# A change to a kernel

A Trainium2 kernel in Tile for eight cores. Each change is traced through the code before it is run; then its result is given, and at the end why.

## The inputs

From the reference program:

~~~python
D_MODEL = 2048
BATCH = 1
SEQ = 1024
DEPTH = 1
MIX_WIDTH = D_MODEL
DA_HEADS = 8
DA_HEAD_DIM = 64
DA_WIDTH = DA_HEADS * 2 * DA_HEAD_DIM
GDN_HEADS = 8
GDN_HEAD_DIM = 128
GDN_WIDTH = GDN_HEADS * GDN_HEAD_DIM
CONV_K = 4
GDN_CHUNK = 64
Q_BLOCK = 128
REL_BUCKETS = 32
REL_MAX_DIST = 128
RMS_EPS = 1e-6
NEG_INF = -1e30
IN_COLS = 4 * DA_WIDTH + 4 * GDN_WIDTH + 2 * GDN_HEADS
kernel_name = "hymba_diffattn_gdn_hybrid"
_drawn_inputs = setup_float32
def setup_float32(seed: int = 0) -> dict:
    key = jax.random.key(0)
    ks = jax.random.split(key, 16)
    f32 = jnp.float32
    x = jax.random.normal(ks[0], (BATCH, SEQ, D_MODEL), f32)
    norm_w = 1.0 + 0.02 * jax.random.normal(ks[1], (DEPTH, D_MODEL), f32)
    w_in = jax.random.normal(ks[2], (DEPTH, D_MODEL, IN_COLS), f32) * (D_MODEL ** -0.5)
    w_out = jax.random.normal(ks[3], (DEPTH, MIX_WIDTH, D_MODEL), f32) * (MIX_WIDTH ** -0.5)
    lambda_q1 = 0.1 * jax.random.normal(ks[4], (DEPTH, DA_HEAD_DIM), f32)
    lambda_k1 = 0.1 * jax.random.normal(ks[5], (DEPTH, DA_HEAD_DIM), f32)
    lambda_q2 = 0.1 * jax.random.normal(ks[6], (DEPTH, DA_HEAD_DIM), f32)
    lambda_k2 = 0.1 * jax.random.normal(ks[7], (DEPTH, DA_HEAD_DIM), f32)
    da_subln_w = 1.0 + 0.02 * jax.random.normal(ks[8], (DEPTH, 2 * DA_HEAD_DIM), f32)
    rel_bias = 0.5 * jax.random.normal(ks[9], (REL_BUCKETS, DA_HEADS), f32)
    conv_w = jax.random.normal(ks[10], (DEPTH, CONV_K, 3 * GDN_WIDTH), f32) * (CONV_K ** -0.5)
    a_log = jnp.log(jax.random.uniform(ks[11], (DEPTH, GDN_HEADS), f32, 1.0, 16.0))
    dt_bias = 0.1 * jax.random.normal(ks[12], (DEPTH, GDN_HEADS), f32)
    gdn_norm_w = 1.0 + 0.02 * jax.random.normal(ks[13], (DEPTH, GDN_HEAD_DIM), f32)
    final_norm_w = 1.0 + 0.02 * jax.random.normal(ks[14], (D_MODEL,), f32)
    return {"x": x, "norm_w": norm_w, "w_in": w_in, "w_out": w_out,
            "lambda_q1": lambda_q1, "lambda_k1": lambda_k1, "lambda_q2": lambda_q2, "lambda_k2": lambda_k2,
            "da_subln_w": da_subln_w, "rel_bias": rel_bias, "conv_w": conv_w, "a_log": a_log,
            "dt_bias": dt_bias, "gdn_norm_w": gdn_norm_w, "final_norm_w": final_norm_w}
def setup_float32(seed=0):
    import zlib
    import numpy as np
    out = dict(_drawn_inputs(seed))
    spreads = {}
    factors = {'norm_w': 3.085,
     'lambda_k1': 5.876,
     'lambda_q2': 6.25,
     'da_subln_w': 8.0,
     'dt_bias': 8.0,
     'gdn_norm_w': 8.0,
     'final_norm_w': 2.785}
    for name, (base, spread) in spreads.items():
        noise = np.random.default_rng([zlib.crc32(name.encode()), seed]).standard_normal(out[name].shape)
        drawn = base * np.exp(spread * noise) if base else spread * noise
        out[name] = __import__('jax').numpy.asarray(drawn.astype(out[name].dtype))
    for name, factor in factors.items():
        out[name] = (out[name] * factor).astype(out[name].dtype)
    return out
def setup_inputs():
    return {k: jnp.asarray(v).astype(jnp.bfloat16) for k, v in setup_float32(0).items()}
~~~

## The kernel

This version passes the check below. Parts that the changes do not touch are left out, as marked.

~~~python
import math
import numpy as np
import ml_dtypes
# ... lines 4 to 10 stand in the diff
ACT = mybir.ActivationFunctionType
AX = mybir.AxisListType
T = 1024
D = 2048
KT = 16
NB = 8
EPS = 1e-6
# ... lines 18 to 24 stand in the diff
        "w_out": (None, None, CORES),
        "rel_bias": (None, CORES),
        "a_log": (None, CORES),
        "dt_bias": (None, CORES),
        "final_norm_w": (CORES,),
    }
def _bucket(n):
    n = np.maximum(n, 0)
    large = 16 + (np.log(np.maximum(n, 16).astype(np.float32) / np.float32(16)) / np.float32(math.log(128 / 16)) * np.float32(16)).astype(np.int32)
    large = np.minimum(large, 31)
    return np.where(n < 16, n, large)
def _consts():
    p = np.arange(128)
    ident = np.eye(128, dtype=np.float32)
# ... lines 39 to 53 left out
def kernel(tc, ins, outs):
# ... lines 55 to 57 left out
    w_out = ins["w_out"][0, :, :]
# ... lines 59 to 61 left out
    cb_d = nc.inline_tensor(cb_np, name="cb_const")
    oh_d = nc.inline_tensor(oh_np, name="oh_const")
    rb_d = nc.dram_tensor("rb_scratch", [1, 1152], BF)
    pid = nc.partition_id()
    import contextlib
    es = contextlib.ExitStack()
    with es:
        const = es.enter_context(tc.sbuf_pool(name="const", bufs=1))
        big = es.enter_context(tc.sbuf_pool(name="big", bufs=1))
        wk = es.enter_context(tc.sbuf_pool(name="wk", bufs=2))
        pst = es.enter_context(tc.psum_pool(name="pst", bufs=2))
        ees = contextlib.ExitStack()
        early = ees.enter_context(tc.sbuf_pool(name="early", bufs=1))
        wv = w_in.rearrange("(k p) c -> p k c", p=128)
        xv = x.rearrange("(b p) d -> p b d", p=128)
        wg = early.tile([128, KT, 384], BF, name="wg")
# ... lines 78 to 112 stand in the diff
        nc.scalar.dma_start(out=vrow[29:30, :], in_=ins["gdn_norm_w"][:, :])
        nc.scalar.dma_start(out=cf[:], in_=cf_d[:, :])
        lamv = const.tile([128, 4, 64], BF, name="lamv")
        for i, n in enumerate(("lambda_q1", "lambda_k1", "lambda_q2", "lambda_k2")):
            nc.scalar.dma_start(out=lamv[:, i, :], in_=ins[n][0:1, :].to_broadcast([128, 64]))
        ad = const.tile([128, 2], BF, name="ad")
        nc.scalar.dma_start(out=ad[:, 0:1], in_=ins["a_log"][:, :].to_broadcast([128, 1]))
        nc.scalar.dma_start(out=ad[:, 1:2], in_=ins["dt_bias"][:, :].to_broadcast([128, 1]))
        fw = const.tile([128, 256], BF, name="fw")
        nc.scalar.dma_start(out=fw[:], in_=ins["final_norm_w"][:].unsqueeze(0).to_broadcast([128, 256]))
        rbt = const.tile([33, 1], BF, name="rbt")
        nc.vector.memset(rbt[:], MASKED)
# ... lines 125 to 174 stand in the diff
            nc.vector.tensor_tensor_reduce(lj[:], lamv[:, 2 * i, :], lamv[:, 2 * i + 1, :], 1.0, 0.0, ALU.mult, ALU.add, lam[:, i:i + 1])
        nc.scalar.activation(lam[:, 0:2], lam[:, 0:2], ACT.Exp)
        nc.vector.tensor_tensor(lam[:, 2:3], lam[:, 1:2], lam[:, 0:1], ALU.subtract)
        nc.vector.tensor_scalar(lam[:, 2:3], lam[:, 2:3], -LAMBDA_INIT, None, ALU.add)
        rbrow = const.tile([1, 1152], BF, name="rbrow")
        for c in range(3):
            rps = pst.tile([1, 384], F32, name="rps", tag="t")
            nc.tensor.matmul(rps[:], lhsT=rbt[:], rhs=oht[:, c * 384:(c + 1) * 384], start=True, stop=True)
            nc.scalar.copy(rbrow[:, c * 384:(c + 1) * 384], rps[:])
        nc.sync.dma_start(out=rb_d[:, :], in_=rbrow[:])
        biast = big.tile([128, T], BF, name="biast")
        src = rb_d[:, :]
        biasr = early.tile([128, T], BF, name="biasr")
        nc.sync.dma_start(out=biasr[:], in_=bass.AP(src.tensor, 0, [[1, 128], [1, T]]))
        for h in range(2):
# ... lines 190 to 204 stand in the diff
        beta = const.tile([128, NB], F32, name="beta")
        sp = const.tile([128, 4, NB], F32, name="sp")
        gdec = const.tile([128, NB], F32, name="gdec")
        nc.scalar.activation(ea[:], ad[:, 0:1], ACT.Exp)
        nc.scalar.activation(beta[:], ab[:, :, 0], ACT.Exp, scale=-1.0)
        nc.vector.tensor_scalar(beta[:], beta[:], 1.0, None, ALU.add)
        nc.vector.reciprocal(beta[:], beta[:])
        nc.vector.tensor_scalar(sp[:, 0, :], ab[:, :, 1], dtb[:], None, ALU.add)
        nc.vector.tensor_scalar(sp[:, 1, :], sp[:, 0, :], 0.0, None, ALU.max)
        nc.scalar.activation(sp[:, 2, :], sp[:, 0, :], ACT.Abs)
        nc.scalar.activation(sp[:, 2, :], sp[:, 2, :], ACT.Exp, scale=-1.0)
        nc.scalar.activation(sp[:, 3, :], sp[:, 2, :], ACT.Ln, bias=1.0)
        nc.vector.tensor_tensor(gdec[:], sp[:, 1, :], sp[:, 3, :], ALU.add)
# ... lines 218 to 251 stand in the diff
                nc.tensor.matmul(gr_ps[:, c, :], lhsT=onesf, rhs=gu[:], start=True, stop=True)
            nc.vector.tensor_copy(glast[:, h * 4:h * 4 + 4], gr_ps[:, :, 127])
            md = early.tile([128, 4, 128], F32, name="md")
            nc.vector.tensor_tensor(md[:], causal.unsqueeze(1).to_broadcast([128, 4, 128]), gr_ps[:], ALU.subtract)
            nc.scalar.activation(eG[:, h * 4:h * 4 + 4, :], gr_ps[:], ACT.Exp)
            for c in range(4):
                nc.scalar.activation(Dm[:, h * 4 + c, :], md[:, c, :], ACT.Exp, bias=gcol[:, h * 4 + c:h * 4 + c + 1])
        expg = const.tile([128, NB], F32, name="expg")
        egl = const.tile([128, NB], F32, name="egl")
        kdf = const.tile([128, NB], F32, name="kdf")
        bge = const.tile([128, NB], F32, name="bge")
        nc.scalar.activation(expg[:], gcol[:], ACT.Exp)
        nc.scalar.activation(egl[:], glast[:], ACT.Exp)
# ... lines 265 to 270 stand in the diff
        for nm, i, sc in (("k", 1, rqk[:, 1, :]), ("q", 0, rqk[:, 0, :]), ("v", 2, beta[:])):
            tp = pst.tile([128, NB, 128], BF, name="tpk", tag="t")
            for c in range(NB):
                nc.tensor.transpose(tp[:, c, :], qkvs[i][:, c * 128:(c + 1) * 128], ident)
            o = big.tile([128, NB, 128], BF, name=f"tok_{nm}")
            nc.vector.tensor_tensor(o[:], tp[:], bcn(sc), ALU.mult)
            tok[nm] = o
        kh, qh, vb = tok["k"], tok["q"], tok["v"]
        hT = {}
        for nm in ("k", "q"):
            tp = pst.tile([128, NB, 128], BF, name="tph", tag="t")
            for c in range(NB):
                nc.tensor.transpose(tp[:, c, :], tok[nm][:, c, :], ident)
            o = big.tile([128, NB, 128], BF, name=f"hT_{nm}")
            nc.scalar.copy(o[:], tp[:])
# ... lines 286 to 299 stand in the diff
            def gp(dt=F32):
# ... lines 301 to 308 stand in the diff
                    nc.tensor.matmul(ps[:, c, :], lhsT=lhs[:, c, :], rhs=rhs[:, c, :], start=True, stop=True)
                return ps
            def tr4(a):
                ps = gp(BF)
                for c in range(4):
                    nc.tensor.transpose(ps[:, c, :], a[:, c, :], ident)
                return ps
            def ev(nm, ps, eng):
                o = st(nm)
                if eng == "a":
                    nc.scalar.copy(o[:], ps[:])
                else:
                    nc.vector.tensor_copy(o[:], ps[:])
                return o
            def evadd(nm, ps, a):
                o = st(nm)
                nc.vector.tensor_tensor(o[:], ps[:], a[:], ALU.add)
# ... lines 326 to 332 stand in the diff
            for i, c in enumerate(cs):
                nc.tensor.matmul(kk[:, i, :], lhsT=khT[:, c, :], rhs=khT[:, c, :], start=True, stop=True)
            N = st("N")
            for i, c in enumerate(cs):
                nc.vector.scalar_tensor_tensor(N[:, i, :], kk[:, i, :], nbeta[:, c:c + 1], Dm[:, c, :], ALU.mult, ALU.mult)
            for i, c in enumerate(cs):
                nc.tensor.matmul(qk[:, i, :], lhsT=qhT[:, c, :], rhs=khT[:, c, :], start=True, stop=True)
            qkm = st("qkm")
            nc.vector.tensor_tensor(qkm[:], qk[:], Dm[:, g * 4:g * 4 + 4, :], ALU.mult)
            qkt_ps = tr4(qkm)
            nc.scalar.copy(qkT[:, g * 4:g * 4 + 4, :], qkt_ps[:])
            NT = ev("NT", tr4(N), "a")
            N0, N0T = mask("N0", N, masks[0]), mask("N0T", NT, masksT[0])
            NlT = [None] + [mask(f"N{l}T", NT, masksT[l]) for l in (1, 2, 3)]
            idb = ident.unsqueeze(1).to_broadcast([128, 4, 128])
            Y = st("Y0")
            nc.vector.tensor_tensor(Y[:], N0T[:], idb, ALU.add)
            P, PT = N0, N0T
            for lv in range(3):
# ... lines 352 to 356 left out
                Y = evadd("Y", mm4(P, Y), Y)
            X = ev("X", tr4(Y), "a")
            for l in (1, 2, 3):
                C = ev("C", mm4(NlT[l], X), "a")
                if l < 3:
                    Xn = evadd("Xn", mm4(Y, C), X)
                    Y = evadd("Y", mm4(C, Y), Y)
                    X = Xn
                else:
                    ps = mm4(C, Y)
                    nc.vector.tensor_tensor(YT[:, g * 4:g * 4 + 4, :], ps[:], Y[:], ALU.add)
            ps = gp()
            for i, c in enumerate(cs):
                nc.tensor.matmul(ps[:, i, :], lhsT=kbg[:, c, :], rhs=YT[:, c, :], start=True, stop=True)
            nc.scalar.mul(nwT[:, g * 4:g * 4 + 4, :], ps[:], -1.0)
        qT = big.tile([128, T], BF, name="qT")
        kTt = big.tile([128, T], BF, name="kTt")
        for s, dst in ((0, qT), (1, kTt)):
# ... lines 375 to 392 stand in the diff
            nc.scalar.activation(th[:], ps[:, 128:384], ACT.Tanh, scale=hr[:, b:b + 1])
            gzt = big.tile([128, 256], BF, name=f"gz{b}")
# ... lines 395 to 410 stand in the diff
            nc.gpsimd.tensor_scalar(s1[:, 0:1], s1[:, 0:1], 1.0 / 128, EPS, ALU.mult, ALU.add)
            nc.gpsimd.tensor_tensor(s1[:, 1:2], s1[:, 0:1], neghalf[:, 0:1], ALU.pow)
            nc.gpsimd.tensor_tensor(s1[:, 1:2], s1[:, 1:2], hr[:, b:b + 1], ALU.mult)
            og = wk.tile([128, 128], BF, name="og")
# ... lines 415 to 514 stand in the diff
~~~

## The check

Each version is built for the chip and then run in the instruction-level simulator with its race detector on. The run must end, and the outputs must be finite and agree with the reference within bounds. A version can fail by a data race, a semaphore race, a deadlock, NaN or inf, wrong values, a read of memory that it has not written, or a refusal by the build. The simulator fills memory that was never written with NaN and refuses most reads of bytes that still belong to an earlier tile. Tile gives a tile its slot at its first write; tiles of one tag take their slots in the order in which the code first writes them, while other ready work may be reordered; a deadlock over slots is found when the kernel is built. The race detector takes semaphore waits and drains, with what follows from them, as order. Queue order serves between TensorE's matmuls and transposes, except in the row-tile case below; on another engine it does not order a compute instruction's write after an earlier compute instruction's read, whatever the distance. It also counts as data races, when nothing orders them, two engines on one PSUM bank and 32-partition quadrant, reads included; two matmuls from different row tiles of one tiling mode into one bank and quadrant; and two Pool instructions in which different Q7 cores both read or both write the same 16 partitions, the cores being counted from each operand's start partition. A wait on an engine's compute instruction covers its earlier compute instructions. Most reads of SBUF or PSUM bytes last written under another tensor's name are refused, padding included.

## Change 1, to the kernel above

~~~diff
--- before.py
+++ after.py
@@ -4,7 +4,6 @@
 import concourse.bass as bass
 import concourse.tile as tile
 from concourse import mybir
-from concourse.kernels.custom_comms.mesh import tile_mesh_allgather_device
 BF = mybir.dt.bfloat16
 F32 = mybir.dt.float32
 ALU = mybir.AluOpType
@@ -18,7 +17,9 @@
 LAMBDA_INIT = 0.8 - 0.6 * math.exp(-0.3 * 0)
 CORES = ("core_a", "core_b", "hbm")
 GROUPS = [list(range(8))]
-NPIECE = 4
+KL = 4
+NXP = (16 - KL) // 4
+PIECES = [(0, 1), (2, 3), (4, 5), (6,), (7,)]
 MASKED = -1e30
 def input_shard_spec():
     return {
@@ -78,35 +79,45 @@
         wqk = early.tile([128, KT, 256], BF, name="wqk")
         wx = big.tile([128, KT, 384], BF, name="wx")
         wab = early.tile([128, KT, 16], BF, name="wab")
-        xT = [big.tile([128, T], BF, name=f"xT{k}") for k in range(KT)]
-        def wsec(dst, col, sec, k0, k1):
-            nc.sync.dma_start(out=dst[:, k0:k1, col * 128:(col + 1) * 128], in_=wv[:, k0:k1, bass.ds(pid * 128 + sec * 1024, 128)])
+        xT = [big.tile([128, T], BF, name=f"xT{k}") for k in range(KL)]
+        xg = [big.tile([128, 8, 4, 128], BF, name=f"xg{j}") for j in range(NXP)]
+        xo = early.tile([128, D], BF, name="xo")
+        xTo = early.tile([128, KT, 128], BF, name="xTo")
+        def xrhs(kt, h):
+            if kt < KL:
+                return xT[kt][:, h * 512:(h + 1) * 512].rearrange("p (a b) -> p a b", a=4)
+            return xg[(kt - KL) // 4][:, h * 4:(h + 1) * 4, (kt - KL) % 4, :]
+        def xblk(kt, b):
+            if kt < KL:
+                return xT[kt][:, b * 128:(b + 1) * 128]
+            return xg[(kt - KL) // 4][:, b, (kt - KL) % 4, :]
+        def wsec(dst, col, sec, k0, k1, eng=None):
+            (eng or nc.sync).dma_start(out=dst[:, k0:k1, col * 128:(col + 1) * 128], in_=wv[:, k0:k1, bass.ds(pid * 128 + sec * 1024, 128)])
         cb = const.tile([128, 11 * 128], BF, name="cb")
         ident = cb[:, 0:128]
         onesb = cb[:, 128:256]
         masks = [cb[:, 256 + i * 128:384 + i * 128] for i in range(4)]
+        masksT = [cb[:, 768 + i * 128:896 + i * 128] for i in range(4)]
         flip = cb[:, 1280:1408]
-        masksT = [cb[:, 768 + i * 128:896 + i * 128] for i in range(4)]
         cf = const.tile([128, 512], F32, name="cf")
         identf, upperf, onesf, causal = (cf[:, i * 128:(i + 1) * 128] for i in range(4))
-        nc.scalar.dma_start(out=cb[:], in_=cb_d[:, :])
+        nc.sync.dma_start(out=xo[:], in_=x[bass.ds(pid * 128, 128), :])
+        nc.scalar.dma_start(out=cb[:, 0:128], in_=cb_d[:, 0:128])
         vrow = const.tile([32, 128], BF, name="vrow")
         nc.vector.memset(vrow[:], 0.0)
         nc.scalar.dma_start(out=vrow[0:16, :], in_=ins["norm_w"][0, :].rearrange("(k p) -> k p", p=128))
         xps = []
-        for kp in range(8):
-            xp = early.tile([128, NB, 256], BF, name="xp", bufs=4)
+        for kp in range(KL // 2):
+            xp = early.tile([128, NB, 256], BF, name="xp", bufs=KL // 2)
             nc.sync.dma_start(out=xp[:], in_=xv[:, :, kp * 256:(kp + 1) * 256])
             xps.append(xp)
-            if kp % 2 == 0:
-                for s in range(3):
-                    wsec(wg, s, 4 + s, kp * 2, kp * 2 + 4)
-        nc.sync.dma_start(out=wab[:], in_=wv[:, :, 8192:8208])
-        for s in range(2):
-            wsec(wqk, s, s, 0, KT)
-        wsec(wx, 0, 2, 0, KT)
-        wsec(wx, 1, 3, 0, KT)
-        wsec(wx, 2, 7, 0, KT)
+            for s in range(3):
+                wsec(wg, s, 4 + s, kp * 2, kp * 2 + 2)
+        nc.scalar.dma_start(out=cb[:, 128:], in_=cb_d[:, 128:])
+        nc.scalar.dma_start(out=wab[:], in_=wv[:, :, 8192:8208])
+        for k0 in range(KL, KT, 4):
+            for s in range(3):
+                wsec(wg, s, 4 + s, k0, k0 + 4)
         for s in range(3):
             nc.scalar.dma_start(out=vrow[16 + 4 * s:20 + 4 * s, :], in_=ins["conv_w"][0, :, bass.ds(pid * 128 + s * 1024, 128)])
         nc.scalar.dma_start(out=vrow[28:29, :], in_=ins["da_subln_w"][:, :])
@@ -125,50 +136,79 @@
         nc.scalar.dma_start(out=rbt[0:32, :], in_=ins["rel_bias"][:, :])
         oht = early.tile([33, 1152], BF, name="oht")
         nc.scalar.dma_start(out=oht[:], in_=oh_d[:, :])
+        for s in range(2):
+            wsec(wqk, s, s, 0, KT)
+        wsec(wx, 0, 2, 0, KT)
+        wsec(wx, 1, 3, 0, KT)
+        wsec(wx, 2, 7, 0, KT)
         neghalf = const.tile([128, 16], F32, name="neghalf")
         nc.gpsimd.memset(neghalf[:], -0.5)
-        vt_ps = pst.tile([128, 32], BF, name="vt_ps", tag="t")
-        nc.tensor.transpose(vt_ps[:], vrow[:], ident[0:32, 0:32])
         vt = const.tile([128, 32], F32, name="vt")
-        nc.vector.tensor_copy(vt[:], vt_ps[:])
-        nc.vector.tensor_scalar(vt[:, 28:29], vt[:, 28:29], 1.0 - LAMBDA_INIT, None, ALU.mult)
-        ss = const.tile([128, NB, 8], F32, name="ss")
-        sqj = wk.tile([128, 256], BF, name="sqj")
-        qkv_pre = []
-        with tc.psum_pool(name="psA", bufs=1) as psA:
+        vt_ps = pst.tile([128, 16], BF, name="vt_ps", tag="t")
+        nc.tensor.transpose(vt_ps[:], vrow[0:16, :], ident[0:16, 0:16])
+        nc.vector.tensor_copy(vt[:, 0:16], vt_ps[:])
+        sqo = early.tile([128, D], BF, name="sqo")
+        rown = const.tile([128, 4], F32, name="rown")
+        nc.scalar.activation(sqo[:], xo[:], ACT.Square, accum_out=rown[:, 0:1])
+        nc.vector.tensor_scalar(rown[:, 1:2], rown[:, 0:1], 1.0 / D, EPS, ALU.mult, ALU.add)
+        nc.gpsimd.tensor_tensor(rown[:, 2:3], rown[:, 1:2], neghalf[:, 0:1], ALU.pow)
+        arecv = const.tile([128, 8, 6], BF, name="arecv")
+        asend = const.tile([128, 8, 6], BF, name="asend")
+        with tc.collective(replica_groups=GROUPS, shared_outs=[t[:] for t in xg] + [arecv[:]], sems=NXP + 1) as cc:
+            for j in list(range(NXP)) + [-1]:
+                k0 = KL + 4 * j
+                tp = pst.tile([128, 4, 128], BF, name="tpo", tag="t")
+                for k in range(4):
+                    nc.tensor.transpose(tp[:, k, :], xo[:, (k0 + k) * 128:(k0 + k + 1) * 128], ident)
+                nc.vector.tensor_tensor(xTo[:, k0:k0 + 4, :], tp[:], vt[:, k0:k0 + 4].unsqueeze(2).to_broadcast([128, 4, 128]), ALU.mult)
+                if j >= 0:
+                    inc = cc.remote_dma_broadcast_einops(xg[j][:], xTo[:, k0:k0 + 4, :], remote_sem=cc.sems[j], repeat="R p k t -> S p R k t")
+                    cc.wait_inc(cc.sems[j], inc, acquire=[xg[j][:]])
+            qkv_pre = []
+            psA_cm = tc.psum_pool(name="psA", bufs=1)
+            psA = psA_cm.__enter__()
             acc = [[psA.tile([128, 512], F32, name=f"acc{s}{h}") for h in range(2)] for s in range(3)]
-            for kt in range(KT):
+            def p1(kt):
+                for s in range(3):
+                    for h in range(2):
+                        nc.tensor.matmul(acc[s][h][:].rearrange("p (a b) -> p a b", a=4), lhsT=wg[:, kt, s * 128:(s + 1) * 128], rhs=xrhs(kt, h), start=kt == 0, stop=kt == KT - 1)
+            for kt in range(KL):
                 xp = xps[kt // 2]
-                if kt % 2 == 0:
-                    for b in range(NB):
-                        nc.scalar.activation(sqj[:], xp[:, b, :], ACT.Square, accum_out=ss[:, b, kt // 2:kt // 2 + 1])
                 tp = pst.tile([128, T], BF, name="tp", tag="t")
                 for b in range(NB):
                     nc.tensor.transpose(tp[:, b * 128:(b + 1) * 128], xp[:, b, (kt % 2) * 128:(kt % 2 + 1) * 128], ident)
                 nc.vector.tensor_scalar(xT[kt][:], tp[:], vt[:, kt:kt + 1], None, ALU.mult)
-                for s in range(3):
-                    for h in range(2):
-                        nc.tensor.matmul(acc[s][h][:], lhsT=wg[:, kt, s * 128:(s + 1) * 128], rhs=xT[kt][:, h * 512:(h + 1) * 512], start=kt == 0, stop=kt == KT - 1)
-            ssum = const.tile([128, NB], F32, name="ssum")
-            nc.vector.tensor_reduce(ssum[:], ss[:], axis=AX.X, op=ALU.add)
-            nc.vector.tensor_scalar(ssum[:], ssum[:], 1.0 / D, EPS, ALU.mult, ALU.add)
-            rstd = const.tile([128, NB], F32, name="rstd")
-            nc.gpsimd.tensor_tensor(rstd[:], ssum[:], neghalf[:, 0:NB], ALU.pow)
-            rstd_bc = early.tile([128, T], F32, name="rstd_bc")
-            for h in range(2):
-                rb_ps = pst.tile([128, 512], F32, name="rb_ps", tag="t")
-                for c in range(4):
-                    dg = wk.tile([128, 128], F32, name="dg")
-                    nc.vector.tensor_scalar(dg[:], identf, rstd[:, h * 4 + c:h * 4 + c + 1], None, ALU.mult)
-                    nc.tensor.matmul(rb_ps[:, c * 128:(c + 1) * 128], lhsT=onesf, rhs=dg[:], start=True, stop=True)
-                nc.scalar.copy(rstd_bc[:, h * 512:(h + 1) * 512], rb_ps[:])
-            for s in range(3):
-                pre = early.tile([128, T + 3], BF, name=f"pre{s}")
-                nc.gpsimd.memset(pre[:, 0:3], 0.0)
-                for h in range(2):
-                    nc.vector.tensor_tensor(pre[:, 3 + h * 512:3 + (h + 1) * 512], acc[s][h][:], rstd_bc[:, h * 512:(h + 1) * 512], ALU.mult)
-                qkv_pre.append(pre)
-        psB = es.enter_context(tc.psum_pool(name="psB", bufs=2))
+                p1(kt)
+            p1(KL)
+            abo_ps = pst.tile([128, 16], F32, name="abo_ps", tag="t")
+            for kt in range(KT):
+                nc.tensor.matmul(abo_ps[:], lhsT=xTo[:, kt, :], rhs=wab[:, kt, :], start=kt == 0, stop=kt == KT - 1)
+            abo = const.tile([128, 8, 3], F32, name="abo")
+            nc.vector.tensor_scalar(abo[:, :, 0:2], abo_ps[:].rearrange("p (j h) -> p h j", j=2), rown[:, 2:3], None, ALU.mult)
+            nc.vector.tensor_copy(abo[:, :, 2:3], rown[:, 2:3].unsqueeze(1).to_broadcast([128, 8, 1]))
+            nc.vector.tensor_copy(asend[:, :, 0:3], abo[:])
+            nc.vector.tensor_tensor(asend[:, :, 3:6], abo[:], asend[:, :, 0:3], ALU.subtract)
+            inc = cc.remote_dma_broadcast_einops(arecv[:], asend[:], remote_sem=cc.sems[NXP], rearrange="R p S f -> S p R f")
+            cc.wait_inc(cc.sems[NXP], inc, acquire=[arecv[:]])
+        for kt in range(KL + 1, KT):
+            p1(kt)
+        abr = const.tile([128, NB, 3], F32, name="abr")
+        nc.vector.tensor_tensor(abr[:], arecv[:, :, 0:3], arecv[:, :, 3:6], ALU.add)
+        ab = abr[:, :, 0:2]
+        rstd = const.tile([128, NB], F32, name="rstd")
+        nc.vector.tensor_copy(rstd[:], abr[:, :, 2])
+        vt_ps2 = pst.tile([128, 32], BF, name="vt_ps2", tag="t")
+        nc.tensor.transpose(vt_ps2[:], vrow[:], ident[0:32, 0:32])
+        nc.vector.tensor_copy(vt[:, 16:32], vt_ps2[:, 16:32])
+        nc.vector.tensor_scalar(vt[:, 28:29], vt[:, 28:29], 1.0 - LAMBDA_INIT, None, ALU.mult)
+        rstd_bc = early.tile([128, T], F32, name="rstd_bc")
+        for h in range(2):
+            rb_ps = pst.tile([128, 512], F32, name="rb_ps", tag="t")
+            for c in range(4):
+                dg = wk.tile([128, 128], F32, name="dg")
+                nc.vector.tensor_scalar(dg[:], identf, rstd[:, h * 4 + c:h * 4 + c + 1], None, ALU.mult)
+                nc.tensor.matmul(rb_ps[:, c * 128:(c + 1) * 128], lhsT=onesf, rhs=dg[:], start=True, stop=True)
+            nc.scalar.copy(rstd_bc[:, h * 512:(h + 1) * 512], rb_ps[:])
         lam = const.tile([128, 4], F32, name="lam")
         lj = const.tile([128, 64], F32, name="lj")
         for i in range(2):
@@ -190,15 +230,6 @@
             fps = pst.tile([128, 512], F32, name="fps", tag="t")
             nc.tensor.matmul(fps[:], lhsT=flip, rhs=biasr[:, h * 512:(h + 1) * 512], start=True, stop=True)
             nc.scalar.copy(biast[:, h * 512:(h + 1) * 512], fps[:])
-        ab_ps = psB.tile([128, NB, 2], F32, name="ab_ps", tag="gd")
-        wab_l = early.tile([128, KT, 2], BF, name="wab_l")
-        wabv = wab[:].rearrange("p k (j h) -> p k j h", h=8)
-        nc.gpsimd.tensor_copy(wab_l[:], wabv[:, :, :, bass.ds(pid, 1)].squeeze(3))
-        for b in range(NB):
-            for kt in range(KT):
-                nc.tensor.matmul(ab_ps[:, b, :], lhsT=xT[kt][:, b * 128:(b + 1) * 128], rhs=wab_l[:, kt, :], start=kt == 0, stop=kt == KT - 1)
-        ab = const.tile([128, NB, 2], F32, name="ab")
-        nc.vector.tensor_tensor(ab[:], ab_ps[:], rstd[:].unsqueeze(2).to_broadcast([128, NB, 2]), ALU.mult)
         ea = const.tile([128, 1], F32, name="ea")
         dtb = const.tile([128, 1], F32, name="dtb")
         nc.vector.tensor_copy(dtb[:], ad[:, 1:2])
@@ -218,34 +249,15 @@
         nc.vector.tensor_scalar(gdec[:], gdec[:], ea[:], -1.0, ALU.mult, ALU.mult)
         nbeta = const.tile([128, NB], F32, name="nbeta")
         nc.vector.tensor_scalar(nbeta[:], beta[:], -1.0, None, ALU.mult)
-        qkvs = []
-        for s in range(3):
-            y = early.tile([128, T], F32, name="convy")
-            pre = qkv_pre[s]
-            nc.vector.tensor_scalar(y[:], pre[:, 0:T], vt[:, 16 + 4 * s:17 + 4 * s], None, ALU.mult)
-            for j in range(1, 4):
-                nc.vector.scalar_tensor_tensor(y[:], pre[:, j:j + T], vt[:, 16 + 4 * s + j:17 + 4 * s + j], y[:], ALU.mult, ALU.add)
-            o = early.tile([128, T], BF, name=f"silu{s}")
-            nc.scalar.activation(o[:], y[:], ACT.Silu)
-            qkvs.append(o)
-        st_ps = psB.tile([128, 3, NB], F32, name="st_ps", tag="gd")
-        for i in range(2):
-            sq = early.tile([128, T], BF, name="sqqk")
-            nc.gpsimd.tensor_tensor(sq[:], qkvs[i][:], qkvs[i][:], ALU.mult)
-            for c in range(NB):
-                nc.tensor.matmul(st_ps[:, i, c:c + 1], lhsT=sq[:, c * 128:(c + 1) * 128], rhs=onesb[:, 0:1], start=True, stop=True)
-        nc.tensor.matmul(st_ps[:, 2, :], lhsT=upperf, rhs=gdec[:], start=True, stop=True)
-        rqk = const.tile([128, 2, NB], F32, name="rqk")
+        gc_ps = pst.tile([128, NB], F32, name="gc_ps", tag="t")
+        nc.tensor.matmul(gc_ps[:], lhsT=upperf, rhs=gdec[:], start=True, stop=True)
         gcol = const.tile([128, NB], F32, name="gcol")
-        nc.vector.tensor_scalar(rqk[:], st_ps[:, 0:2, :], EPS, None, ALU.add)
-        nc.vector.tensor_copy(gcol[:], st_ps[:, 2, :])
-        nc.gpsimd.tensor_tensor(rqk[:], rqk[:], neghalf[:].rearrange("p (a b) -> p a b", a=2), ALU.pow)
-        nc.vector.tensor_scalar(rqk[:, 0, :], rqk[:, 0, :], 128.0 ** -0.5, None, ALU.mult)
+        nc.vector.tensor_copy(gcol[:], gc_ps[:])
         Dm = big.tile([128, NB, 128], BF, name="Dm")
         eG = big.tile([128, NB, 128], BF, name="eG")
         glast = const.tile([128, NB], F32, name="glast")
         for h in range(2):
-            gr_ps = psB.tile([128, 4, 128], F32, name="gr_ps", tag="gd")
+            gr_ps = pst.tile([128, 4, 128], F32, name="gr_ps", tag="t")
             for c in range(4):
                 gu = wk.tile([128, 128], F32, name="gu")
                 nc.gpsimd.tensor_scalar(gu[:], upperf, gdec[:, h * 4 + c:h * 4 + c + 1], None, ALU.mult)
@@ -265,6 +277,34 @@
         nc.vector.tensor_tensor(kdf[:], glast[:], gcol[:], ALU.subtract)
         nc.scalar.activation(kdf[:], kdf[:], ACT.Exp)
         nc.vector.tensor_tensor(bge[:], beta[:], expg[:], ALU.mult)
+        for s in range(3):
+            pre = early.tile([128, T + 3], BF, name=f"pre{s}")
+            nc.gpsimd.memset(pre[:, 0:3], 0.0)
+            for h in range(2):
+                nc.vector.tensor_tensor(pre[:, 3 + h * 512:3 + (h + 1) * 512], acc[s][h][:], rstd_bc[:, h * 512:(h + 1) * 512], ALU.mult)
+            qkv_pre.append(pre)
+        psA_cm.__exit__(None, None, None)
+        psB = es.enter_context(tc.psum_pool(name="psB", bufs=2, reuse_waits="tile"))
+        qkvs = []
+        for s in range(3):
+            y = early.tile([128, T], F32, name="convy")
+            pre = qkv_pre[s]
+            nc.vector.tensor_scalar(y[:], pre[:, 0:T], vt[:, 16 + 4 * s:17 + 4 * s], None, ALU.mult)
+            for j in range(1, 4):
+                nc.vector.scalar_tensor_tensor(y[:], pre[:, j:j + T], vt[:, 16 + 4 * s + j:17 + 4 * s + j], y[:], ALU.mult, ALU.add)
+            o = early.tile([128, T], BF, name=f"silu{s}")
+            nc.scalar.activation(o[:], y[:], ACT.Silu)
+            qkvs.append(o)
+        st_ps = psB.tile([128, 2, NB], F32, name="st_ps", tag="gd")
+        for i in range(2):
+            sq = early.tile([128, T], BF, name="sqqk")
+            nc.gpsimd.tensor_tensor(sq[:], qkvs[i][:], qkvs[i][:], ALU.mult)
+            for c in range(NB):
+                nc.tensor.matmul(st_ps[:, i, c:c + 1], lhsT=sq[:, c * 128:(c + 1) * 128], rhs=onesb[:, 0:1], start=True, stop=True)
+        rqk = const.tile([128, 2, NB], F32, name="rqk")
+        nc.vector.tensor_scalar(rqk[:], st_ps[:], EPS, None, ALU.add)
+        nc.gpsimd.tensor_tensor(rqk[:], rqk[:], neghalf[:].rearrange("p (a b) -> p a b", a=2), ALU.pow)
+        nc.vector.tensor_scalar(rqk[:, 0, :], rqk[:, 0, :], 128.0 ** -0.5, None, ALU.mult)
         def bcn(col):
             return col.unsqueeze(2).to_broadcast([128, NB, 128])
         tok = {}
@@ -286,14 +326,14 @@
             hT[nm] = o
         khT, qhT = hT["k"], hT["q"]
         kbg = big.tile([128, NB, 128], BF, name="kbg")
-        kdec = big.tile([128, NB, 128], BF, name="kdec")
-        qgT = big.tile([128, NB, 128], BF, name="qgT")
+        kdec = kh
+        qgT = eG
         for c in range(NB):
             nc.gpsimd.tensor_scalar(kbg[:, c, :], kh[:, c, :], bge[:, c:c + 1], None, ALU.mult)
             nc.gpsimd.tensor_scalar(kdec[:, c, :], kh[:, c, :], kdf[:, c:c + 1], None, ALU.mult)
         nc.gpsimd.tensor_tensor(qgT[:], qhT[:], eG[:], ALU.mult)
-        YT = big.tile([128, NB, 128], BF, name="YT")
-        nwT = big.tile([128, NB, 128], BF, name="nwT")
+        YT = big.tile([128, NB, 128], BF, name="YT", tag="tok_q")
+        nwT = big.tile([128, NB, 128], BF, name="nwT", tag="hT_k")
         qkT = big.tile([128, NB, 128], BF, name="qkT")
         for g in range(2):
             cs = list(range(g * 4, g * 4 + 4))
@@ -301,8 +341,8 @@
                 return psB.tile([128, 4, 128], dt, name="gp", tag="gd")
             def st(nm):
                 if nm in ("N1T", "N2T", "N3T"):
-                    return wk.tile([128, 4, 128], BF, name=nm)
-                return wk.tile([128, 4, 128], BF, name="st", bufs=12)
+                    return early.tile([128, 4, 128], BF, name=nm, bufs=2)
+                return early.tile([128, 4, 128], BF, name="st", bufs=12)
             def mm4(lhs, rhs, dt=F32):
                 ps = gp(dt)
                 for c in range(4):
@@ -326,7 +366,7 @@
                 return o
             def mask(nm, a, m):
                 o = st(nm)
-                nc.vector.tensor_tensor(o[:], a[:], m.unsqueeze(1).to_broadcast([128, 4, 128]), ALU.mult)
+                nc.gpsimd.tensor_tensor(o[:], a[:], m.unsqueeze(1).to_broadcast([128, 4, 128]), ALU.mult)
                 return o
             kk = gp()
             qk = gp()
@@ -375,18 +415,27 @@
             for h in range(2):
                 ps = psB.tile([128, 512], F32, name="pqk", tag="pj")
                 for kt in range(KT):
-                    nc.tensor.matmul(ps[:], lhsT=wqk[:, kt, s * 128:(s + 1) * 128], rhs=xT[kt][:, h * 512:(h + 1) * 512], start=kt == 0, stop=kt == KT - 1)
+                    nc.tensor.matmul(ps[:].rearrange("p (a b) -> p a b", a=4), lhsT=wqk[:, kt, s * 128:(s + 1) * 128], rhs=xrhs(kt, h), start=kt == 0, stop=kt == KT - 1)
                 if s == 0:
                     nc.vector.scalar_tensor_tensor(dst[:, h * 512:(h + 1) * 512], ps[:], 0.125, rstd_bc[:, h * 512:(h + 1) * 512], ALU.mult, ALU.mult)
                 else:
                     nc.vector.tensor_tensor(dst[:, h * 512:(h + 1) * 512], ps[:], rstd_bc[:, h * 512:(h + 1) * 512], ALU.mult)
+        ees.close()
+        late = es.enter_context(tc.sbuf_pool(name="late", bufs=2, reuse_waits="tile"))
+        wo = late.tile([128, KT, 256], BF, name="wo", bufs=1)
+        xres = late.tile([128, NB, 256], BF, name="xres", bufs=1)
+        nc.sync.dma_start(out=wo[:], in_=w_out.rearrange("(k p) c -> p k c", p=128))
+        nc.sync.dma_start(out=xres[:], in_=xv[:, :, bass.ds(pid * 256, 256)])
+        gathg = [late.tile([128, 8, 512], BF, name=f"gathg{i}", bufs=1) for i in range(2)]
+        gathd = [late.tile([128, 8, len(p) * 128], BF, name=f"gathd{i}", bufs=1) for i, p in enumerate(PIECES)]
+        yall = [late.tile([128, 8, len(p) * 258], BF, name=f"yall{i}", bufs=1) for i, p in enumerate(PIECES)]
         hr = const.tile([128, NB], F32, name="hr")
         nc.vector.tensor_scalar(hr[:], rstd[:], 0.5, None, ALU.mult)
         vda, gz = [], []
-        for b in range(NB):
+        def project(b):
             ps = psB.tile([128, 384], F32, name="pvz", tag="pj")
             for kt in range(KT):
-                nc.tensor.matmul(ps[:], lhsT=xT[kt][:, b * 128:(b + 1) * 128], rhs=wx[:, kt, :], start=kt == 0, stop=kt == KT - 1)
+                nc.tensor.matmul(ps[:], lhsT=xblk(kt, b), rhs=wx[:, kt, :], start=kt == 0, stop=kt == KT - 1)
             v = big.tile([128, 128], BF, name=f"vda{b}")
             nc.scalar.activation(v[:], ps[:, 0:128], ACT.Copy, scale=rstd[:, b:b + 1])
             th = wk.tile([128, 256], F32, name="th")
@@ -395,16 +444,7 @@
             nc.vector.scalar_tensor_tensor(gzt[:], th[:], 1.0, ps[:, 128:384], ALU.add, ALU.mult)
             vda.append(v)
             gz.append(gzt)
-        ees.close()
-        late = es.enter_context(tc.sbuf_pool(name="late", bufs=2))
-        wo = late.tile([128, KT, 256], BF, name="wo", bufs=1)
-        xres = late.tile([128, NB, 256], BF, name="xres", bufs=1)
-        nc.scalar.dma_start(out=xres[:], in_=xv[:, :, bass.ds(pid * 256, 256)])
-        nc.scalar.dma_start(out=wo[:], in_=w_out.rearrange("(k p) c -> p k c", p=128))
-        PB = NB // NPIECE
-        SW = PB * 256 + 2 * PB
-        mine = [None] * NPIECE
-        def epilogue(o_ps, b, col, which):
+        def epilogue(o_ps, b, col, which, dst):
             jk = wk.tile([128, 128], BF, name="jk")
             s1 = wk.tile([128, 2], F32, name="eps_s")
             nc.scalar.activation(jk[:], o_ps[:], ACT.Square, accum_out=s1[:, 0:1])
@@ -415,100 +455,125 @@
             nc.vector.scalar_tensor_tensor(og[:], o_ps[:], s1[:, 1:2], gz[b][:, which * 128:(which + 1) * 128], ALU.mult, ALU.mult)
             tp = pst.tile([128, 128], BF, name="otp", tag="t")
             nc.tensor.transpose(tp[:], og[:], ident)
-            nc.vector.tensor_scalar(mine[b // PB][:, which, (b % PB) * 128:(b % PB + 1) * 128], tp[:], vt[:, col:col + 1], None, ALU.mult)
-        S = wk.tile([128, 128], F32, name="S")
-        Sb = None
-        yh = [None] * NB
-        if True:
+            nc.scalar.activation(dst, tp[:], ACT.Copy, scale=vt[:, col:col + 1])
+        state = {}
+        def gdn(b, dst):
+            S, Sb = state.get("S"), state.get("Sb")
+            vn_ps = psB.tile([128, 128], F32, name="vn_ps", tag="gd")
+            nc.tensor.matmul(vn_ps[:], lhsT=YT[:, b, :], rhs=vb[:, b, :], start=True, stop=b == 0)
+            if b:
+                nc.tensor.matmul(vn_ps[:], lhsT=nwT[:, b, :], rhs=Sb[:], start=False, stop=True)
+            vn = wk.tile([128, 128], BF, name="vn")
+            nc.vector.tensor_copy(vn[:], vn_ps[:])
+            if b < NB - 1:
+                kv = psB.tile([128, 128], F32, name="kv", tag="gd")
+                nc.tensor.matmul(kv[:], lhsT=kdec[:, b, :], rhs=vn[:], start=True, stop=True)
+                Sbn = wk.tile([128, 128], BF, name="Sb")
+                Sn = wk.tile([128, 128], F32, name="S")
+                if b:
+                    nc.vector.scalar_tensor_tensor(Sbn[:], S[:], egl[:, b:b + 1], kv[:], ALU.mult, ALU.add)
+                    nc.vector.scalar_tensor_tensor(Sn[:], S[:], egl[:, b:b + 1], kv[:], ALU.mult, ALU.add)
+                else:
+                    nc.vector.tensor_copy(Sbn[:], kv[:])
+                    nc.vector.tensor_copy(Sn[:], kv[:])
+                state["S"], state["Sb"] = Sn, Sbn
+            og_ps = psB.tile([128, 128], F32, name="og_ps", tag="gd")
+            if b:
+                nc.tensor.matmul(og_ps[:], lhsT=qgT[:, b, :], rhs=Sb[:], start=True, stop=False)
+            nc.tensor.matmul(og_ps[:], lhsT=qkT[:, b, :], rhs=vn[:], start=b == 0, stop=True)
+            epilogue(og_ps, b, 29, 1, dst)
+        def attend(b, dst):
+            n = (b + 1) * 128
+            ps_p, dgs = [], []
+            for m in range(2):
+                sb = wk.tile([128, T], F32, name="sb")
+                mx = wk.tile([128, 4], F32, name="mx")
+                pieces = [(c0, min(c0 + 512, n)) for c0 in range(0, n, 512)]
+                for pi, (c0, c1) in enumerate(pieces):
+                    sps = psB.tile([128, 512], F32, name="sps", tag="sc")
+                    nc.tensor.matmul(sps[:, 0:c1 - c0], lhsT=qT[m * 64:(m + 1) * 64, b * 128:(b + 1) * 128], rhs=kTt[m * 64:(m + 1) * 64, c0:c1], start=True, stop=True)
+                    off = T - n
+                    nc.vector.tensor_tensor_reduce(sb[:, c0:c1], sps[:, 0:c1 - c0], biast[:, off + c0:off + c1], -1.0, 3e38 if pi == 0 else mx[:, 0:1], ALU.add, ALU.min, mx[:, pi:pi + 1])
+                pt = wk.tile([128, T], BF, name=f"pt{m}")
+                last = len(pieces) - 1
+                nc.scalar.activation(pt[:, 0:n], sb[:, 0:n], ACT.Exp, scale=-1.0, bias=mx[:, last:last + 1], accum_out=mx[:, 2:3])
+                nc.vector.reciprocal(mx[:, 3:4], mx[:, 2:3])
+                dgb = wk.tile([128, 128], BF, name=f"dgb{m}")
+                if m == 0:
+                    nc.vector.tensor_scalar(dgb[:], ident, mx[:, 3:4], None, ALU.mult)
+                else:
+                    nc.vector.tensor_scalar(dgb[:], ident, mx[:, 3:4], lam[:, 2:3], ALU.mult, ALU.mult)
+                ps_p.append(pt)
+                dgs.append(dgb)
+            at = wk.tile([128, T], BF, name="at")
+            for c0 in range(0, b + 1, 4):
+                c1 = min(c0 + 4, b + 1)
+                aps = pst.tile([128, 512], F32, name="aps", tag="t")
+                for c in range(c0, c1):
+                    for m in range(2):
+                        nc.tensor.matmul(aps[:, (c - c0) * 128:(c - c0 + 1) * 128], lhsT=ps_p[m][:, c * 128:(c + 1) * 128], rhs=dgs[m][:], start=m == 0, stop=m == 1)
+                nc.scalar.copy(at[:, c0 * 128:c1 * 128], aps[:, 0:(c1 - c0) * 128])
+            o_ps = psB.tile([128, 128], F32, name="o_ps", tag="sc")
+            for c in range(b + 1):
+                nc.tensor.matmul(o_ps[:], lhsT=at[:, c * 128:(c + 1) * 128], rhs=vda[c][:], start=c == 0, stop=c == b)
+            epilogue(o_ps, b, 28, 0, dst)
+        with tc.collective(replica_groups=GROUPS, shared_outs=[t[:] for t in gathg + gathd + yall], sems=2 + 2 * len(PIECES)) as cc:
+            nsem = [0]
+            def send(dst, src, pat):
+                sem = cc.sems[nsem[0]]
+                nsem[0] += 1
+                inc = cc.remote_dma_broadcast_einops(dst, src, remote_sem=sem, repeat=pat)
+                cc.wait_inc(sem, inc, acquire=[dst])
+            def outproj(i):
+                blocks = PIECES[i]
+                ysend = late.tile([128, 2 * 258], BF, name="ysend")
+                n = len(blocks)
+                yf = late.tile([128, 2], F32, name="yf")
+                for bb, blk in enumerate(blocks):
+                    ops = psB.tile([128, 256], F32, name="ops", tag="pj")
+                    nc.tensor.matmul(ops[:], lhsT=ident, rhs=xres[:, blk, :], start=True, stop=False)
+                    for r_ in range(8):
+                        nc.tensor.matmul(ops[:], lhsT=gathg[blk // 4][:, r_, (blk % 4) * 128:(blk % 4 + 1) * 128], rhs=wo[:, 8 + r_, :], start=False, stop=False)
+                    for r_ in range(8):
+                        nc.tensor.matmul(ops[:], lhsT=gathd[i][:, r_, bb * 128:(bb + 1) * 128], rhs=wo[:, r_, :], start=False, stop=r_ == 7)
+                    yj = wk.tile([128, 256], BF, name="yj")
+                    nc.scalar.activation(yj[:], ops[:], ACT.Square, accum_out=yf[:, bb:bb + 1])
+                    nc.vector.tensor_tensor(ysend[:, bb * 256:(bb + 1) * 256], ops[:], fw[:], ALU.mult)
+                yl = ysend[:, n * 256:]
+                nc.vector.tensor_copy(yl[:, 0:n], yf[:, 0:n])
+                nc.vector.tensor_tensor(yl[:, n:2 * n], yf[:, 0:n], yl[:, 0:n], ALU.subtract)
+                send(yall[i][:], ysend[:, 0:n * 258], "R p f -> S p R f")
+            def finish(i):
+                blocks = PIECES[i]
+                n = len(blocks)
+                fs = wk.tile([128, 2, 2], F32, name="fs")
+                for bb in range(n):
+                    nc.vector.tensor_reduce(fs[:, 0, bb:bb + 1], yall[i][:, :, n * 256 + bb::n], axis=AX.XY, op=ALU.add)
+                nc.vector.tensor_scalar(fs[:, 0, 0:n], fs[:, 0, 0:n], 1.0 / D, EPS, ALU.mult, ALU.add)
+                nc.gpsimd.tensor_tensor(fs[:, 1, 0:n], fs[:, 0, 0:n], neghalf[:, 0:n], ALU.pow)
+                for bb, blk in enumerate(blocks):
+                    ot = yall[i][:, :, bb * 256:(bb + 1) * 256]
+                    nc.vector.tensor_scalar(ot, ot, fs[:, 1, bb:bb + 1], None, ALU.mult)
+                    nc.sync.dma_start(out=out[blk * 128:(blk + 1) * 128, :].rearrange("p (r c) -> p r c", r=8), in_=ot)
             for b in range(NB):
-                if b % PB == 0:
-                    mine[b // PB] = late.tile([128, 2, PB * 128], BF, name="mine")
-                vn_ps = psB.tile([128, 128], F32, name="vn_ps", tag="gd")
-                nc.tensor.matmul(vn_ps[:], lhsT=YT[:, b, :], rhs=vb[:, b, :], start=True, stop=b == 0)
-                if b:
-                    nc.tensor.matmul(vn_ps[:], lhsT=nwT[:, b, :], rhs=Sb[:], start=False, stop=True)
-                vn = wk.tile([128, 128], BF, name="vn")
-                nc.vector.tensor_copy(vn[:], vn_ps[:])
-                if b < NB - 1:
-                    kv = psB.tile([128, 128], F32, name="kv", tag="gd")
-                    nc.tensor.matmul(kv[:], lhsT=kdec[:, b, :], rhs=vn[:], start=True, stop=True)
-                    Sbn = wk.tile([128, 128], BF, name="Sb")
-                    Sn = wk.tile([128, 128], F32, name="S")
-                    if b:
-                        nc.vector.scalar_tensor_tensor(Sbn[:], S[:], egl[:, b:b + 1], kv[:], ALU.mult, ALU.add)
-                        nc.vector.scalar_tensor_tensor(Sn[:], S[:], egl[:, b:b + 1], kv[:], ALU.mult, ALU.add)
-                    else:
-                        nc.vector.tensor_copy(Sbn[:], kv[:])
-                        nc.vector.tensor_copy(Sn[:], kv[:])
-                og_ps = psB.tile([128, 128], F32, name="og_ps", tag="gd")
-                if b:
-                    nc.tensor.matmul(og_ps[:], lhsT=qgT[:, b, :], rhs=Sb[:], start=True, stop=False)
-                nc.tensor.matmul(og_ps[:], lhsT=qkT[:, b, :], rhs=vn[:], start=b == 0, stop=True)
-                epilogue(og_ps, b, 29, 1)
-                if b < NB - 1:
-                    S, Sb = Sn, Sbn
-                n = (b + 1) * 128
-                ps_p, dgs = [], []
-                for m in range(2):
-                    sb = wk.tile([128, T], F32, name="sb")
-                    mx = wk.tile([128, 4], F32, name="mx")
-                    pieces = [(c0, min(c0 + 512, n)) for c0 in range(0, n, 512)]
-                    for pi, (c0, c1) in enumerate(pieces):
-                        sps = psB.tile([128, 512], F32, name="sps", tag="sc")
-                        nc.tensor.matmul(sps[:, 0:c1 - c0], lhsT=qT[m * 64:(m + 1) * 64, b * 128:(b + 1) * 128], rhs=kTt[m * 64:(m + 1) * 64, c0:c1], start=True, stop=True)
-                        off = T - n
-                        nc.vector.tensor_tensor_reduce(sb[:, c0:c1], sps[:, 0:c1 - c0], biast[:, off + c0:off + c1], -1.0, 3e38 if pi == 0 else mx[:, 0:1], ALU.add, ALU.min, mx[:, pi:pi + 1])
-                    pt = wk.tile([128, T], BF, name=f"pt{m}")
-                    last = len(pieces) - 1
-                    nc.scalar.activation(pt[:, 0:n], sb[:, 0:n], ACT.Exp, scale=-1.0, bias=mx[:, last:last + 1], accum_out=mx[:, 2:3])
-                    nc.vector.reciprocal(mx[:, 3:4], mx[:, 2:3])
-                    dgb = wk.tile([128, 128], BF, name=f"dgb{m}")
-                    if m == 0:
-                        nc.vector.tensor_scalar(dgb[:], ident, mx[:, 3:4], None, ALU.mult)
-                    else:
-                        nc.vector.tensor_scalar(dgb[:], ident, mx[:, 3:4], lam[:, 2:3], ALU.mult, ALU.mult)
-                    ps_p.append(pt)
-                    dgs.append(dgb)
-                at = wk.tile([128, T], BF, name="at")
-                for c0 in range(0, b + 1, 4):
-                    c1 = min(c0 + 4, b + 1)
-                    aps = pst.tile([128, 512], F32, name="aps", tag="t")
-                    for c in range(c0, c1):
-                        for m in range(2):
-                            nc.tensor.matmul(aps[:, (c - c0) * 128:(c - c0 + 1) * 128], lhsT=ps_p[m][:, c * 128:(c + 1) * 128], rhs=dgs[m][:], start=m == 0, stop=m == 1)
-                    nc.scalar.copy(at[:, c0 * 128:c1 * 128], aps[:, 0:(c1 - c0) * 128])
-                o_ps = psB.tile([128, 128], F32, name="o_ps", tag="sc")
-                for c in range(b + 1):
-                    nc.tensor.matmul(o_ps[:], lhsT=at[:, c * 128:(c + 1) * 128], rhs=vda[c][:], start=c == 0, stop=c == b)
-                epilogue(o_ps, b, 28, 0)
-                if b % PB == PB - 1:
-                    i = b // PB
-                    gath = late.tile([128, 8, 2, PB * 128], BF, name="gath")
-                    ysend = late.tile([128, SW], BF, name="ysend")
-                    yall = late.tile([128, 8, SW], BF, name="yall")
-                    tile_mesh_allgather_device(tc, gath[:], mine[i][:], "R p a f -> S p R a f", replica_groups=GROUPS)
-                    yf = late.tile([128, PB], F32, name="yf")
-                    yl = ysend[:, PB * 256:]
-                    for bb in range(PB):
-                        blk = i * PB + bb
-                        ops = psB.tile([128, 256], F32, name="ops", tag="pj")
-                        for kt in range(KT):
-                            nc.tensor.matmul(ops[:], lhsT=gath[:, kt % 8, kt // 8, bb * 128:(bb + 1) * 128], rhs=wo[:, kt, :], start=kt == 0, stop=kt == KT - 1)
-                        y = wk.tile([128, 256], F32, name="y")
-                        nc.vector.tensor_tensor(y[:], ops[:], xres[:, blk, :], ALU.add)
-                        yj = wk.tile([128, 256], BF, name="yj")
-                        nc.scalar.activation(yj[:], y[:], ACT.Square, accum_out=yf[:, bb:bb + 1])
-                        nc.vector.tensor_tensor(ysend[:, bb * 256:(bb + 1) * 256], y[:], fw[:], ALU.mult)
-                    nc.vector.tensor_copy(yl[:, 0:PB], yf[:])
-                    nc.vector.tensor_tensor(yl[:, PB:2 * PB], yf[:], yl[:, 0:PB], ALU.subtract)
-                    tile_mesh_allgather_device(tc, yall[:], ysend[:], "R p f -> S p R f", replica_groups=GROUPS)
-                    for bb in range(PB):
-                        blk = i * PB + bb
-                        fs = wk.tile([128, 2], F32, name="fs")
-                        fsum = yall[:, :, PB * 256 + bb::PB]
-                        nc.vector.tensor_reduce(fs[:, 0:1], fsum, axis=AX.XY, op=ALU.add)
-                        nc.vector.tensor_scalar(fs[:, 0:1], fs[:, 0:1], 1.0 / D, EPS, ALU.mult, ALU.add)
-                        nc.gpsimd.tensor_tensor(fs[:, 1:2], fs[:, 0:1], neghalf[:, 0:1], ALU.pow)
-                        ot = yall[:, :, bb * 256:(bb + 1) * 256]
-                        nc.vector.tensor_scalar(ot, ot, fs[:, 1:2], None, ALU.mult)
-                        nc.sync.dma_start(out=out[blk * 128:(blk + 1) * 128, :].rearrange("p (r c) -> p r c", r=8), in_=ot)
+                project(b)
+                if b % 4 == 0:
+                    mg = late.tile([128, 512], BF, name="mineg")
+                gdn(b, mg[:, (b % 4) * 128:(b % 4 + 1) * 128])
+                if b % 4 == 3:
+                    send(gathg[b // 4][:], mg[:], "R p f -> S p R f")
+                i = next(i for i, p in enumerate(PIECES) if b in p)
+                if b == PIECES[i][0]:
+                    md_ = late.tile([128, 256], BF, name="mined")
+                off = PIECES[i].index(b) * 128
+                attend(b, md_[:, off:off + 128])
+                if b == PIECES[i][-1]:
+                    send(gathd[i][:], md_[:, 0:len(PIECES[i]) * 128], "R p f -> S p R f")
+                    if i:
+                        outproj(i - 1)
+                    if i > 1:
+                        finish(i - 2)
+            n = len(PIECES)
+            outproj(n - 1)
+            finish(n - 2)
+            finish(n - 1)
~~~

### Trace

1. Hunks in order.
 - The mesh all-gather import goes. `NPIECE` becomes `KL = 4`, `NXP = 3`, and `PIECES` with five pieces.
 - `xT` shrinks to 4 tiles. `xg` (3), `xo` and `xTo` are new, with `xrhs`/`xblk` as accessors.
 - DMAs are reordered and `cb` is loaded in two parts.
 - A first collective sends `xTo` into `xg` and `asend` into `arecv`, on 4 semaphores. `psA` opens inside it, and `abo_ps`, `tpo` and `vt_ps2` join tag `t`.
 - The old `ab` block goes. `gc_ps` and `gr_ps` move to `pst`, and the conv block moves behind them.
 - `kdec = kh`, `qgT = eG`; `YT` takes tag `tok_q`, `nwT` tag `hT_k`. `st` moves to `early`, and `mask` moves to Pool.
 - `early` closes before the `late` tiles and before `project`. A second collective has `gathg` (2), `gathd` (5), `yall` (5) and 12 semaphores. The block loop is split into functions.

2. First collective, `j` = 0, 1, 2, -1: `k0` = 4, 8, 12, 0, so `xTo` is filled for all 16 chunks. Three sends go to `xg[0..2]` on semaphores 0, 1, 2, and `arecv` uses semaphore 3; `sems=NXP + 1` is 4. Each send is followed by a `wait_inc` with `acquire` on its destination. `p1(KL)` reads `xg[0]`, whose acquire stands earlier in the code. `xrhs(15, 1)` gives `xg[2][:, 4:8, 3, :]`, which is 4 x 128 columns against `acc` viewed as 4 x 128. Indices agree.

3. Is `ab` the same quantity? `wab` columns are (j h), `abo_ps` is viewed as `p h j`, and slot S of `asend` goes to rank S by `"R p S f -> S p R f"`. So `arecv[p, R]` holds token block R for this head, and the high and low bf16 parts are added back. `abo[:, :, 2:3]` carries rstd. `vt[:, 0:16]` comes from `vt_ps`, and columns 16 to 31 from `vt_ps2`, before the conv reads them. Closed.

4. PSUM: `pst` 2 banks plus `psA` 6 is 8. After the exit, `psB` with tags `gd`, `pj`, `sc` at 2 each is 6, again 8. `gr_ps` at 4 x 128 x 4 = 2048 bytes fills one bank. The `acc` tiles are read into `pre` before `psA_cm.__exit__`. Nothing in tag `t` waits for a later tile of that tag: each is evacuated by the lines after it.

5. Does `nwT` with tag `hT_k` deadlock? Its first write is at the end of g=0, while khT is still read by `kk` and `qk` of g=1. At that point the g=0 `ps` holds one `gd` slot. `kk` of g=1 can take the other; N is computed from it on VectorE and frees it; `qk` takes it and performs the last khT read. None of these needs nwT, and the 12 `st` slots hold only g=0 tiles whose readers do not need nwT either. So hT_k is released and the ScalarE write follows. It depends on reordering, which the check allows. `YT` over `tok_q` is simpler: `qh` is read last by the hT_q transposes.

6. `kdec = kh`: for each c, `kbg` reads `kh[:, c, :]` first, then the in-place write follows; khT was transposed earlier, and Tile tracks the write after the read. `qgT = eG` is elementwise in place. `mask` on Pool takes N, NT and `cb`, all SBUF; the Trainium skill's GPSIMD page forbids only PSUM there, and the `tr4` result passes through `ev` first.

7. Space per partition. `early`: wg 12288, wqk 8192, wab 512, xo, xTo and sqo 12288, xp 8192, biasr 2048, oht 2304, rstd_bc 4096, md 2048, pre 6162, convy 4096, silu 6144, sqqk 2048, st 12288, masks 6144: about 88850. `late`: about 83200. `big` about 75800, `wk` about 29800, `const` about 10000. The peak is near 204400 against about 212990 usable by the Trainium skill's SBUF page. It fits, with some 8 KiB left.

8. `outproj` arithmetic: `which` 1 used `wo[8 + r]`, and the new code uses `wo[:, 8 + r_, :]` with `gathg`, and `wo[:, r_, :]` with `gathd`. The residual enters through `ident` with `start=True`. The ScalarE and VectorE reads of `ops` share a bank, but Tile serialises a same-bank pair within a tensor. Values agree.

9. Semaphore count in the second collective: sends are 2 `gathg`, 5 `gathd`, 5 `yall`, which is 12 = `2 + 2 * len(PIECES)`. Each index is used once.

10. Is every `gathg` written before `outproj` reads it? The writer is `if b % 4 == 3: send(gathg[b // 4][:], mg[:], ...)`, so `gathg[0]` at b=3 and `gathg[1]` at b=7. The reader is `gathg[blk // 4][:, r_, ...]`, called by `if i: outproj(i - 1)` at the last block of piece i. Run by hand:
 - b=1: i=0, send `gathd[0]`, no outproj.
 - b=3: `gathg[0]` sent, then i=1, send `gathd[1]`, `outproj(0)`, blocks 0 and 1, `gathg[0]`. Good.
 - b=5: i=2, `outproj(1)`, blocks 2 and 3, `gathg[0]`. Good.
 - b=6: i=3 since `PIECES[3]` is `(6,)`. Send `gathd[3]`, then `outproj(2)`, blocks 4 and 5. `blk // 4` is 1, so the matmuls read `gathg[1]`.
 - b=7: `mg` becomes complete and only now `send(gathg[1][:], ...)` and its `wait_inc(..., acquire=[gathg[1]])` are traced.
 So at b=6 the matmuls read `gathg[1]`, 8 ranks by 128 columns for each of the two blocks, one trip before any send to it.

11. Could something else order or fill it? Tile derives read-after-write from the order of the code, so a read traced before the write is not made to wait for it; the later acquire becomes a write after that read. The matmuls wait for `gathd[2]` and `wo`, neither of which covers `gathg[1]`. No other line writes `gathg[1]`; listing it in `shared_outs` names it as a destination and shows no data. Its bytes lie in `late`, which takes over the space of the closed `early` pool, so they are unwritten or hold bytes of an earlier tile. Column 384 to 511 of `mg`, block 7, does not even exist yet at b=6, so a correct value there is impossible on any schedule that keeps the traced order.

12. The remaining places: `outproj(3)` at b=7 (block 6) and `outproj(4)` after the loop (block 7) come after the send of `gathg[1]`. `finish(0)` at b=5, `finish(1)` at b=6 and `finish(2)` at b=7 each follow the `yall` send of their piece. Slice `n * 256 + bb::n` for n=1 gives 2 columns, high and low. Clean.

13. Weighing: the read of `gathg[1]` in `outproj(2)` is certain on the traced order. A peer's early write into `gathg[1]` could also race with that read, but it is possible rather than certain, and it comes behind the plain fact that the bytes were not written under that name. NaN in the output would be a later consequence. The forecast is a refused read of unwritten or foreign bytes at the out projection of blocks 4 and 5.

Verdict before the run: it reads memory that it has not written, or goes out of bounds (chance of passing: 4 in 100).

### Result

The version read memory that it had not written, or went out of bounds.

~~~text
concourse.bass_interp.WorkerFailure: Worker process crashed during simulation: 1 (exit code 1), 2 (exit code 1), 3 (exit code 1), 4 (exit code 1), 5 (exit code 1), 6 (exit code 1), 8 (exit code 1)
Worker 1 raised RuntimeError: Attempt to read data for sbuf tensor gathg1_1092 (id: 152) accessed memory that's potentially conflicting with
- wab_119 (line 81, id: 9)
(The other workers' errors are in this exception's `raised`, and on stderr.)
~~~

## Trying a fix

Steps 10 and 11 found this. The message's `gathg1_1092` is `gathg[1]`, read by `outproj(2)` at b=6 before its send at b=7; `wab_119` is the closed `early` tile whose bytes it took over. Pieces 2 and 3 must wait for that send.

~~~diff
--- before.py
+++ after.py
@@ -556,4 +556,5 @@
                     nc.vector.tensor_scalar(ot, ot, fs[:, 1, bb:bb + 1], None, ALU.mult)
                     nc.sync.dma_start(out=out[blk * 128:(blk + 1) * 128, :].rearrange("p (r c) -> p r c", r=8), in_=ot)
+            nxt = 0
             for b in range(NB):
                 project(b)
@@ -570,6 +571,7 @@
                 if b == PIECES[i][-1]:
                     send(gathd[i][:], md_[:, 0:len(PIECES[i]) * 128], "R p f -> S p R f")
-                    if i:
-                        outproj(i - 1)
+                    while nxt < i and PIECES[nxt][-1] | 3 <= b:
+                        outproj(nxt)
+                        nxt += 1
                     if i > 1:
                         finish(i - 2)
~~~

`outproj(0)` and `outproj(1)` stay at b=3 and b=5; b=6 runs none; b=7 runs pieces 2 and 3 after the `gathg[1]` send, and piece 4 follows the loop. `finish(1)` and `finish(2)` still follow their sends. The count stays 12 and no tile is added. The remaining risk is a race or wrong value at block 7 or in the last pieces, which the refused read hid; the build and the earlier stages already ran. Chance of passing: 80 in 100.

The patched version passed the check.

The pass confirms that tracing `outproj(2)` after the `gathg[1]` send clears the refused read, and that no later fault fails the check; the patched version was not run on a chip. It cures the fault. Blocks 4 and 5 give up their out projection at b = 6, ahead of block 7's `project`, `gdn` and `attend`. Sending the GDN half once per piece would be another place to mend.

## Why change 1 failed

The deciding rule, from the tools' source, is that `cc.wait_inc`, as called here, only declares a coming count, and this core's later accesses to the `acquire=` buffers wait for it. A read traced earlier waits for nothing from that send. Before the change, `tile_mesh_allgather_device(tc, gath[:], mine[i][:], ...)` stood ahead of the matmuls that read `gath`, in the same trip and for the same blocks.

A chip would be harmed too (not run): by the code nothing holds these matmuls until the peers' data lands, so blocks 4 and 5 could be computed from leftover bytes.

The trace in hindsight. The forecast was right. Step 10 decided it by running the loop to b = 6; step 11 rightly put the bytes in space taken over from `early`, which the naming of `wab` bears out. Step 11's clause that the later acquire becomes a write after that read says nothing of the peers: by the rule above the declaration executes nothing, so it holds no peer's write behind that read, as step 13's possible early write itself allows. Step 13's possible race hangs on the same early read; in the patched version every read of `gathg[1]` is traced after its send and waits for the announced count. The failing version was itself built and reached the simulator, which settles in the build that the tag reuse of step 5 does not deadlock and that the tiles of step 7 fit; the patched version keeps both and passes.

To carry over. When a gather is split into groups of a different size from the pieces that consume it, run the loop by hand for every consumer call, short pieces included, and check that the send filling each group it indexes is traced earlier.
